# A change to a kernel

A Trainium2 kernel in raw Bass. Each change is traced through the code before it is run; then its result is given, and at the end why.

## The inputs

From the reference program:

~~~python
D_MODEL = 1024
BATCH = 1
SEQ = 1024
DEPTH = 1
DEC_BATCH = 8
DEC_SEQ = 16
PAST_LEN = 256
CHUNK = 64
EPS = 1e-6
SSM_HEADS = 32
SSM_HEADDIM = 64
D_INNER = SSM_HEADS * SSM_HEADDIM
D_STATE = 128
SSM_GROUPS = 8
HEADS_PER_GROUP = SSM_HEADS // SSM_GROUPS
CONV_W = 4
CONV_DIM = D_INNER + 2 * SSM_GROUPS * D_STATE
GROUP_NORM_DIM = D_INNER // SSM_GROUPS
N_HEADS = 16
N_KV = 4
HEAD_DIM = 64
Q_PER_KV = N_HEADS // N_KV
WINDOW = 128
WIN_CHUNKS = WINDOW // CHUNK
ATTN_DIM = N_HEADS * HEAD_DIM
KV_DIM = N_KV * HEAD_DIM
ATTN_SCALE = HEAD_DIM ** -0.5
PEER_HEADS = 8
N_KEYS = 128
N_EXPERTS = N_KEYS * N_KEYS
PEER_TOPK = 16
D_KEY = 256
D_HALF = D_KEY // 2
PEER_BLOCK = 256
OFF_XBC = D_INNER
OFF_DT = OFF_XBC + CONV_DIM
OFF_Q = OFF_DT + SSM_HEADS
OFF_K = OFF_Q + ATTN_DIM
OFF_V = OFF_K + KV_DIM
OFF_GATE = OFF_V + KV_DIM
IN_DIM = OFF_GATE + 2 * D_MODEL
kernel_name = "hybrid_ssd_swa_peer_stream_step"
~~~

The reference program's inputs, by name, type and shape:

~~~text
x_prompt: float32 [1, 1024, 1024]
x_sample: float32 [8, 16, 1024]
cache_attn_k: float32 [1, 8, 128, 4, 64]
cache_attn_v: float32 [1, 8, 128, 4, 64]
state_conv: float32 [1, 8, 3, 4096]
state_ssm: float32 [1, 8, 32, 64, 128]
c_prompt: float32 [1, 1024]
c_sample: float32 [8, 1024]
ada_w: float32 [1, 1024, 6144]
ada_b: float32 [1, 6144]
norm1_g: float32 [1, 1024]
w_in: float32 [1, 1024, 9760]
conv_w: float32 [1, 4, 4096]
conv_b: float32 [1, 4096]
dt_bias: float32 [1, 32]
a_log: float32 [1, 32]
d_skip: float32 [1, 32]
ssm_norm_g: float32 [1, 2048]
attn_sinks: float32 [1, 16]
w_branch_ssm: float32 [1, 2048, 1024]
w_branch_attn: float32 [1, 1024, 1024]
w_out: float32 [1, 1024, 1024]
norm2_g: float32 [1, 1024]
peer_wq: float32 [1, 1024, 2048]
peer_keys: float32 [1, 8, 2, 128, 128]
peer_u: float32 [1, 16384, 1024]
peer_v: float32 [1, 16384, 1024]
final_g: float32 [1024]
~~~

## The kernel

This version passes the check below. Parts that the changes do not touch are left out, as marked.

~~~python
import concourse.bass as bass
from concourse import mybir
from contextlib import ExitStack
P = 128
D = 1024
KD = D // P
SEQ = 1024
NB, TS = 8, 16
T = SEQ + NB * TS
NT = T // P
HALF = P // 2
NC_ = 1 + NB
# ... lines 13 to 15 left out
CW = T // 3
# ... lines 17 to 23 left out
H, HD, N = 32, 64, 128
G, R = 8, 4
INNER, CONV = H * HD, H * HD + 2 * G * N
TAPS = 4
NKV, QH, DH = 4, 4, 64
# ... lines 29 to 32 left out
MZ, MG, MQ, MK, MX = INNER // P, 2 * D // P, ATTN // P, KV // P, CONV // P
TZ, TG, TQ = 0, MZ, MZ + MG
# ... lines 35 to 43 left out
ds = bass.ds
START = 1
AHEAD = 1
C_ID, C_ONE, C_TRI, C_STRI, C_NEG, C_AM, C_IOTA, C_BM = 0, 128, 256, 512, 768, 1024, 1280, 1408
C_N = C_BM + NB
L_ID, L_ONE, L_IOTA, L_N = 0, P, 2 * P, 3 * P
class Steps:
    def __init__(self, eng, sem, per_turn=0, turn=0, before=0):
        self.eng, self.sem, self.per_turn, self.turn = eng, sem, per_turn, turn
        self.before = self.n = before
    def step(self, ins):
        ins.then_inc(self.sem, 1)
        self.n += 1
    def wait(self):
        self.eng.wait_ge(self.sem, self.turn * self.per_turn + self.n + START)
    def link(self, ins):
        self.step(ins)
        self.wait()
    def close(self):
        assert self.n - self.before == self.per_turn, (self.n - self.before, self.per_turn)
# ... lines 64 to 70 left out
    def sb(name, shape, dt=F32):
        return ctx.enter_context(nc.sbuf_tensor(name, shape, dt))
    def pb(name, shape):
        return ctx.enter_context(nc.psum_tensor(name, shape, F32))
    def sem(name, n=None, at=START):
        got = [nc.alloc_semaphore(name if n is None else f"{name}{i}") for i in range(n or 1)]
        held.extend(got)
        for s in got:
            if at:
                starter = (nc.gpsimd, nc.vector, nc.scalar, nc.sync)[s.num % 4]
                starter.sem_inc(s, at)
        return got[0] if n is None else got
# ... lines 83 to 90 left out
    for which, at in ((0, KD), (1, 4 * KD)):
# ... lines 92 to 103 left out
        sb, pb, sem = open_(nc, ctx)
        c, w = sb("cond", [P, KD, NC_]), sb("ada_ring", [P, 2, MB, KD, P])
        cs, bias, g1 = per["cond"], per["ada_b"], per["norm_g"]
        conds = sb("fr_conds", [NC_, M, P])
        x, out = sb("n1_x", [P, KD, T]), sb("n1_out", [P, 2, T])
        sq, total, rs = sb("n1_sq", [P, 2, T]), sb("n1_total", [P, T]), sb("n1_rs", [P, NT])
# ... lines 110 to 112 left out
        w_in, mm, copied, x_in = sem("fr_w_in", 2), sem("fr_mm", 2), sem("fr_copied", 2), sem("fr_x_in", KD)
        squared, added, summed, rooted, rec_r, spread_r = (sem("fr_" + n) for n in ("squared", "added", "summed", "rooted", "rec", "spread"))
        turned, mod_r, normed, moved, hi_r, lo_r, chain = (sem("fr_" + n) for n in ("turned", "mod", "normed", "moved", "hi", "lo", "chain"))
        first_in, first_hi, first_lo = sem("fr_first_in", 2), sem("fr_first_hi"), sem("fr_first_lo")
        block = begin(nc, ctx)
        ident, ones = per["const"][:, C_ID:C_ID + P], per["const"][:, C_ONE:C_ONE + P]
# ... lines 119 to 249 left out
SPLIT = ((0, 0), (0, 1), (1, 0))
# ... lines 251 to 258 left out
        last = product3_step(nc, ps, w, x, kt, k)
    return last
def phase_projection(nc, io, per, h, scr, vec, w, w2, ps):
# ... lines 262 to 267 left out
    with ExitStack() as ctx:
        sb, pb, sem = open_(nc, ctx)
# ... lines 270 to 296 left out
        w_in, mm = sem("pr_w_in", 2, at=START + 16), [sem("pr_mm0", at=START + 1), sem("pr_mm1")]
# ... lines 298 to 372 left out
                last = nc.tensor.transpose(pv[:, b, at:at + NC_], mod_rows[m % 2][:, m // 2], per["const"][0:NC_, C_ID:C_ID + NC_])
# ... lines 374 to 442 left out
        def _(dve):
# ... lines 444 to 482 left out
            def convolve(i, more):
                ch = Steps(dve, chains, 12, i, before=1)
                for s in range(2):
# ... lines 486 to 496 left out
                    for j in range(TAPS):
                        for _, src, dst in views:
                            if j == 0:
                                ins = nc.vector.tensor_scalar(dst(bufs[0]), src(0), cwt[:, s, 0:1], cwt[:, s, TAPS:TAPS + 1], ALU.mult, ALU.add)
                            else:
                                ins = nc.vector.scalar_tensor_tensor(out=dst(bufs[j]), in0=src(j), scalar=cwt[:, s, j:j + 1], in1=dst(bufs[j - 1]), op0=ALU.mult, op1=ALU.add)
# ... lines 503 to 510 left out
            with dve.Fori(0, XT - 1) as i:
                convolve(i, True)
            convolve(XT - 1, False)
            decays_to_end()
def ssd_groups(nc, io, per, scr, vec, h):
    LAST = NT - 1
    CH = 18
    W = R * HD
# ... lines 519 to 524 stand in the diff
        h0 = sb("sd_h0", [P, NB, W])
        hp = sb("sd_h", [P, W])
        vg = sb("sd_vec", [P, 2, 4, NT, R])
        skip, gain = sb("sd_skip", [P, G, 2]), sb("sd_gain", [P, G, 2])
        sg = sb("sd_skip_gain", [P, 2, 2, 2])
        y, rs = sb("sd_y", [P, 2, 2, T]), sb("sd_rs", [P, NT])
        sq = zT
# ... lines 532 to 538 stand in the diff
        psR = pb("sd_psR", [P, 2, 512])
        psF = pb("sd_psF", [P, 512])
        fw, fw2 = sb("sd_gate_w", [P, KD, P]), [sb("sd_gate_w_" + n, [P, 2, KD, P], F32R) for n in ("hi", "lo")]
        fo = sb("sd_gate_out", [P, 2, CW])
        fw_in, fw_hi, fw_lo = sem("sd_fw_in"), sem("sd_fw_hi", 2), sem("sd_fw_lo", 2)
        f_mm, f_out, f_st = sem("sd_f_mm"), sem("sd_f_out"), sem("sd_f_st", 2)
        x_in, z_in, h_in = sem("sd_in", 2), sem("sd_z_in"), sem("sd_h_in")
        small = sem("sd_small")
        vg_ready = sem("sd_vg", 2)
# ... lines 548 to 555 stand in the diff
        block = begin(nc, ctx)
# ... lines 557 to 616 stand in the diff
                pe.wait_ge(xdt_r[q], u + START)
                pe.wait_ge(bk_r[q], u + START)
                pe.wait_ge(mt_r[q], u + START)
                for j in range(2):
                    nc.tensor.transpose(psT[:, q, j * P:(j + 1) * P], xT[:, s, j, at], ident)
                nc.tensor.transpose(psT[:, q, 2 * P:3 * P], bT[:, s, at], ident)
                mm(psT[:, q, 3 * P:4 * P], bT[:, s, at], cT[:, s, at], start=True, stop=True).then_inc(tr[q], 1)
                pq, n = previous(i, s, c)
                pe.wait_ge(seg_r[pq], n + START)
                pe.wait_ge(ea_r[pq], n + START)
# ... lines 627 to 648 stand in the diff
                pe.wait_ge(y_read[q], u + START)
                pe.wait_ge(h_done[q], u + START)
                if c == LAST:
                    pe.wait_ge(h_in, i * 32 + (s + 1) * 16 + START)
                elif c > 0:
                    pq, n = previous(i, s, c)
                    pe.wait_ge(h_done[pq], n + START)
                for r in range(R):
                    o = psY[HD * (r % 2):HD * (r % 2) + HD, q, (r // 2) * P:(r // 2 + 1) * P]
                    if c == LAST:
                        for b in range(NB):
                            t = slice(b * TS, (b + 1) * TS)
                            mm(o[:, t], h0[:, b, r * HD:(r + 1) * HD], cts[:, q, r, t], start=(b == 0), stop=False, skip_group_check=True)
                    elif c > 0:
# ... lines 663 to 687 stand in the diff
                pe.wait_ge(rec_r, g + 1 + START)
                for n in range(first, end):
                    a, w = COLS[n]
                    if n >= 2:
                        pe.wait_ge(used_r, g * NV + n - 1 + START)
# ... lines 693 to 721 stand in the diff
                    act.wait_ge(f_mm, g * 2 * PIECES - (1 - j) * PIECES + START)
                nc.scalar.copy(fw2[0][:, j], fw[:]).then_inc(fw_hi[j], 1)
            def take_gates(i, s, n):
                g, b = i * 2 + s, n % 2
                act.wait_ge(f_mm, g * 2 * PIECES + n + 1 + START)
                act.wait_ge(f_st[b], (g * PIECES + n // 2) * 16 + START)
                nc.scalar.copy(fo[:, b], psF[:, 0:CW]).then_inc(f_out, 1)
                act.wait_ge(f_out, g * 2 * PIECES + n + 1 + START)
                m, at = n // PIECES, slice(n % PIECES * CW, (n % PIECES + 1) * CW)
                act.dma_start(scr["plain"][ds(g * 2 + (TG + m), 1), :, at].rearrange("m p t -> p (m t)"), fo[:, b]).then_inc(f_st[b], 16)
# ... lines 732 to 772 stand in the diff
            for s in range(2):
                act.wait_ge(y_st[s], G // 2 * 16 + START)
            act.wait_ge(hs_st, G * 16 + START)
            act.wait_ge(hp_st, G * 16 + START)
        @block.gpsimd
        def _(pool):
# ... lines 779 to 786 stand in the diff
                            pool.wait_ge(x_in[s], i * 64 + 64 + START)
                        nc.gpsimd.tensor_tensor(cts[:, q], cT[:, s, at].unsqueeze(1).to_broadcast([P, R, P]), ea[:, q], ALU.mult).then_inc(cts_r[q], 1)
# ... lines 789 to 796 stand in the diff
                v.reciprocal(rs[:], rs[:]).then_inc(rec_r, 1)
            def normalize(i, s, n):
                g = i * 2 + s
                a, w = COLS[n]
# ... lines 801 to 806 stand in the diff
                ins.then_inc(used_r, 1)
# ... lines 808 to 914 stand in the diff
def phase_attention(nc, io, per, scr):
    SCALE = DH ** -0.5
    LAST = NT - 1
    K2 = 2 * P
    with ExitStack() as ctx:
        sb, pb, sem = open_(nc, ctx)
        qT, kT = sb("at_qT", [DH, 2, QH, T]), sb("at_kT", [DH, 2, T])
# ... lines 922 to 932 left out
        psT = pb("at_psT", [P, 2, QH * P])
        psO = pb("at_psO", [P, 2, QH * P])
        small, qk_in, kv_in, qs_r = sem("at_small"), sem("at_qk_in", 2), sem("at_kv_in", 2), sem("at_qsr", 2)
        s_r, m_r, nm_r, es_r, p_r, pn_r, pt_r, ptc_r, o_r, oc_r = (
            sem("at_" + n, 2) for n in ("sr", "mr", "nmr", "esr", "pr", "pnr", "ptr", "ptcr", "or", "ocr"))
        chain, o_st, copied = sem("at_chain"), sem("at_ost", 2), sem("at_kout")
# ... lines 939 to 1105 left out
                    def normalize(c):
                        q, u = tile_(s, c)
                        u = i * NT + u
                        ks = columns(c)
                        n = ks.stop - ks.start
                        dve.wait_ge(p_r[q], u + 1 + START)
                        dve.wait_ge(es_r[q], u + 1 + START)
                        ch.link(vv.tensor_tensor(den[:, q], den[:, q], es[:, q], ALU.add))
                        ch.link(vv.reciprocal(den[:, q], den[:, q]))
                        vv.tensor_tensor(pr[:, q, :, ks], pr[:, q, :, ks], den[:, q].unsqueeze(2).to_broadcast([P, QH, n]), ALU.mult).then_inc(pn_r[q], 1)
# ... lines 1116 to 1130 left out
        sb, pb, sem = open_(nc, ctx)
# ... lines 1132 to 1136 left out
        x_in, x_hi, x_lo, m_hi, m_lo = sem("br_x_in", 2), sem("br_x_hi"), sem("br_x_lo"), sem("br_m_hi"), sem("br_m_lo")
        w_in, w_hi, w_lo, mm, ex_in, opened, scaled, done, stored, gate_r = (
            sem("br_" + n, 2) for n in ("w_in", "w_hi", "w_lo", "mm", "ex_in", "opened", "scaled", "done", "stored", "gate_r"))
        squared, added, summed, rooted = (sem("br_" + n) for n in ("squared", "added", "summed", "rooted"))
        block = begin(nc, ctx)
        ones = per["const"][:, C_ONE:C_ONE + P]
        sq, total = x_new[:, 0], x_new[:, 1]
# ... lines 1144 to 1146 left out
        plain = lambda array, m: array[ds(m, 1)].rearrange("m p t -> p (m t)")
# ... lines 1148 to 1251 left out
            def step(j, i, s, after):
                pe.wait_ge(w_lo[s], i + (j * HALF_T + 1) + START)
                pe.wait_ge(scaled[s], i + j * HALF_T + START)
                for k in range(KD):
                    if j < 3:
                        pe.wait_ge(x_lo, j * KD + k + 1 + START)
                    else:
                        pe.wait_ge(m_lo, k + 1 + START)
                    for a, b in SPLIT:
                        for c in range(3):
                            last = nc.tensor.matmul(ps[:, s, c, 0:CW], w[a][:, s, k], x[j % 2][b][:, k, c * CW:(c + 1) * CW],
                                                    start=(k == 0 and (a, b) == SPLIT[0]), stop=(k == KD - 1 and (a, b) == SPLIT[-1]))
                last.then_inc(mm[s], 1)
# ... lines 1265 to 1279 left out
            def add_squares(m):
                dve.wait_ge(squared, m + 1 + START)
                if m > 1:
                    dve.wait_ge(added, m - 1 + START)
                v.tensor_tensor(total, total, sq, ALU.add).then_inc(added, 1)
# ... lines 1285 to 1335 left out
def phase_peer(nc, io, per, scr):
    with ExitStack() as ctx:
        per = dict(per, late=ctx.enter_context(nc.sbuf_tensor("late_const", [P, L_N], F32)))
        hd = [ctx.enter_context(nc.sbuf_tensor("hd_" + n, [P, KD, TD], F32R)) for n in ("hi", "lo")]
        rows = ctx.enter_context(nc.sbuf_tensor("h_rows", [P, ST, D], F32))
        at = ctx.enter_context(nc.sbuf_tensor("picked_at", [P, ST, HK], U32))
# ... lines 1342 to 1354 left out
        sb, pb, sem = open_(nc, ctx)
        x, out = sb("n2_x", [P, KD, T]), sb("n2_out", [P, 2, T])
        rps, pst = pb("n2_rstd", [P, TB]), pb("n2_pst", [P, 2, ST, P])
        late_in, x_in = sem("n2_late_in"), sem("n2_x_in", KD)
        spread_r, normed, chain, moved, scaled, made, rest, turned, kept = (
            sem("n2_" + n) for n in ("spread", "normed", "chain", "moved", "scaled", "made", "rest", "turned", "kept"))
# ... lines 1361 to 1448 left out
        sb, pb, sem = open_(nc, ctx)
# ... lines 1450 to 1465 left out
        k_in, w_hi, w_lo, mm, q_r, sc_mm, sc_r, done = (sem("pk_" + n, HALVES) for n in ("kin", "whi", "wlo", "mm", "qr", "scmm", "scr", "done"))
        chain, e_in, e_out, out_r, w_in = (sem("pk_" + n) for n in ("chain", "ein", "eout", "outr", "win"))
        tr, copied, ru_out = sem("pk_tr", 2), sem("pk_copied", 2), sem("pk_ruout", 2)
# ... lines 1469 to 1472 left out
        def tile_of(n, s, k):
            return ((n - 1) * 2 + s) * TURNS + k, k % RING, ((n - 1) * 2 + s) * (TURNS // RING) + k // RING
# ... lines 1475 to 1702 left out
    S = 4
    US, UP = NBAT // S, NBAT // 2
    with ExitStack() as ctx:
        sb, pb, sem = open_(nc, ctx)
# ... lines 1707 to 1711 left out
        hot_r, weighed, weighed_too, mm = (sem("gt_" + n, S) for n in ("hot", "weighed", "weighed_too", "mm"))
# ... lines 1713 to 1805 left out
        sb, pb, sem = open_(nc, ctx)
        acc_g = sb("ex_acc_rows", [P, ST, D])
        x_first = u[:].rearrange("p e k c -> p (e k c)")[:, 0:T].unsqueeze(1)
        fg, x_in, early_r = sb("fo_g", [P, KD]), sem("fo_xin", KD), sem("ex_early")
# ... lines 1810 to 1839 left out
                def load_gate(g):
                    for e in range(E):
                        sp.wait_ge(gated[e], g * GB + START)
                    sp.dma_start(gate[:].rearrange("p h e t -> p (h e t)"), scr["gate"][:, ds(g, 1)].rearrange("p g h e t -> p (g h e t)")).then_inc(gate_in, 16)
# ... lines 1844 to 2113 left out
        sb, pb, sem = open_(nc, ctx)
        x_rest = sb("fo_x", [P, KD - AHEAD, T])
        x = [x_first[:, k] for k in range(AHEAD)] + [x_rest[:, k] for k in range(KD - AHEAD)]
        sq, y, rstd = sb("fo_sq", [P, 2, T]), sb("fo_y", [P, KD, T]), sb("fo_rstd", [P, T])
        late = sb("fo_late", [P, 2, P])
        ps, pst = pb("fo_ps", [P, TB]), pb("fo_pst", [P, 2, ST * P])
        x_r, y_st, y_r = sem("fo_xr"), sem("fo_yst"), sem("fo_yr")
        turned, scaled = sem("fo_turned"), sem("fo_scaled")
        squared, summed, rooted, rec_r = (sem("fo_" + n) for n in ("sq", "sum", "root", "rec"))
        block = begin(nc, ctx)
        ident, ones = per["late"][:, L_ID:L_ID + P], per["late"][:, L_ONE:L_ONE + P]
# ... lines 2125 to 2179 left out
    io = dict(io, **outs)
    with ExitStack() as ctx:
        sb, pb, sem = open_(nc, ctx)
        dram = lambda name, shape: nc.dram_tensor(name, shape, F32, kind="Internal").ap()
        scr = {
            "plain": dram("scr_plain", [NPLAIN, P, T]), "xbc": dram("scr_xbc", [MX, P, T]),
            "vd": dram("scr_vd", [P, NT, KV + H]), "ynorm": dram("scr_ynorm", [INNER // P, P, T]),
            "attn": dram("scr_attn", [ATTN // P, P, T]), "merged": dram("scr_merged", [KD, P, T]), "branch": dram("scr_branch", [KD, P, T]),
            "x1": dram("scr_x1", [KD, P, T]), "gate": dram("scr_gate", [P, N_KEYS // GE, TD // HALF, GE, HALF]), "u_rows": dram("scr_u_rows", [N_KEYS * P, D]),
        }
        per = {"mod": sb("mod", [P, 6 * KD, NC_]), "rs2": sb("rs2", [P, NT]),
               "gain": sb("gain", [P, 2, KD, NC_]), "eps": sb("eps", [P, 1]),
               "cond": sb("cond_silu", [P, KD, NC_]), "ada_b": sb("ada_bias", [P, 6 * KD]), "norm_g": sb("norm_gains", [P, 2, KD])}
        nc.vector.memset(per["eps"][:], EPS)
        with nc.sbuf_tensor("const", [P, C_N], F32) as const:
# ... lines 2195 to 2243 left out
        "w_main": tiles(np.concatenate([cols(0, INNER), cols(off_g, 2 * D), cols(off_q, ATTN), cols(off_k, KV), cols(off_xbc, CONV)], 1)),
# ... lines 2245 to 2267 left out
    feed, io = {}, {}
    for name, v in arrays.items():
        feed["in_" + name] = np.ascontiguousarray(v)
        io[name] = nc.dram_tensor("in_" + name, feed["in_" + name].shape, F32, kind="ExternalInput").ap()
# ... lines 2272 to 2287 left out
~~~

## The check

Each version is built for the chip and then run in the instruction-level simulator with its race detector on. The run must end, and the outputs must be finite and agree with the reference within bounds. A version can fail by a data race, a semaphore race, a deadlock, NaN or inf, wrong values, a read of memory that it has not written, or a refusal by the build. The simulator fills memory that was never written with NaN and refuses most reads of bytes that still belong to an earlier tile.

## Change 1, to the kernel above

~~~diff
--- before.py
+++ after.py
@@ -519,6 +519,7 @@
     FP = KD * len(SPLIT)
     PIECES = T // CW
     F = FP * PIECES
+    PAIRS = NB // 2
     with ExitStack() as ctx:
         sb, pb, sem = open_(nc, ctx)
         xT, bT, cT, zT = sb("sd_xT", [P, 2, 2, T]), sb("sd_bT", [P, 2, T]), sb("sd_cT", [P, 2, T]), sb("sd_zT", [P, 2, T])
@@ -532,7 +533,8 @@
         xdt, xe, bk = sb("sd_xdt", [P, 2, W]), sb("sd_xe", [P, 2, W]), sb("sd_bk", [P, 2, N])
         seg, ea, cts = (sb("sd_" + n, [P, 2, R, P]) for n in ("seg", "ea", "cts"))
         dec = mt = seg
-        xeb = sb("sd_xeb", [P, 2, W])
+        xe_own, bk_own, ea_own = sb("sd_xe_own", [P, W]), sb("sd_bk_own", [P, N]), sb("sd_ea_own", [P, NB, R])
+        bkb = sb("sd_bkb", [P, 2, 2, N])
         psT = pb("sd_psT", [P, 2, 512])
         psA = pb("sd_psA", [P, 512])
         psY = pb("sd_psY", [P, 2, 512])
@@ -548,8 +550,8 @@
         tr, cum = sem("sd_tr", 2), sem("sd_cum", 2)
         xdt_r, bk_r, seg_r, ea_r, dec_r, mt_r, cts_r = (sem("sd_" + n, 2) for n in ("xdtr", "bkr", "segr", "ear", "decr", "mtr", "ctsr"))
         y_r, s_r, y_read, h_done = (sem("sd_" + n, 2) for n in ("yr", "sr", "yread", "hdone"))
-        xeb_r, sb_r, sb_done = (sem("sd_" + n, 2) for n in ("xebr", "sbr", "sbdone"))
-        sq_r, var_r, root_r, rec_r, spread_r, used_r = (sem("sd_" + n) for n in ("sqr", "varr", "rootr", "recr", "spreadr", "usedr"))
+        bkb_r, state_mm, state_mul, state_r = (sem("sd_" + n) for n in ("bkbr", "statemm", "statemul", "stater"))
+        sq_r, sum_r, var_r, root_r, rec_r, spread_r, used_r = (sem("sd_" + n) for n in ("sqr", "sumr", "varr", "rootr", "recr", "spreadr", "usedr"))
         y_out, y_st, hs_st, hp_st = sem("sd_yout", 2), sem("sd_yst", 2), sem("sd_hsst"), sem("sd_hpst")
         yg_r = sem("sd_yg")
         chain = sem("sd_chain")
@@ -557,60 +559,66 @@
         ident, ones = per["const"][:, C_ID:C_ID + P], per["const"][:, C_ONE:C_ONE + P]
         tri = [per["const"][:, C_TRI + n * P:C_TRI + (n + 1) * P] for n in range(2)]
         neg = [per["const"][:, C_NEG + n * P:C_NEG + (n + 1) * P] for n in range(2)]
-        def chunk(s, c):
+        def chunk(i, s, c):
             k = s * NT + c
-            return k % 2, k // 2, int(c == LAST), slice(c * P, (c + 1) * P)
+            return k % 2, i * (CH // 2) + k // 2, int(c == LAST), slice(c * P, (c + 1) * P)
         def previous(i, s, c):
             k = s * NT + c - 1
             return k % 2, i * (CH // 2) + k // 2 + 1
-        SEMS_OF = (NB // 2, NB // 2 - 1)
-        def sample_states_done(eng, i, s):
-            q, u, _, _ = chunk(s, LAST)
-            for e in range(2):
-                eng.wait_ge(sb_done[e], (i * 2 + s + 1) * SEMS_OF[e] + START)
-            eng.wait_ge(h_done[q], i * (CH // 2) + u + 1 + START)
         FINAL = (G // 2 - 1, 1)
         NV = len(COLS)
-        SPREAD = {3: (0, 2), 4: (2, NV)}
-        USED = {3: 0, 4: 1, 5: 2}
-        TAKEN = {4: 0, 7: 1}
-        IN_CHUNK = 8
-        IN_CHUNKS = IN_CHUNK * (LAST - 2)
-        IN_ROWS = (2 * F - IN_CHUNKS) // NB
+        GATES = {0: 0, 1: 1, 3: 2, 5: 3, 6: 4, 7: 5}
+        STATES = {1: (0,), 2: (1, 2), 3: (3,)}
+        MASKS = {0: (0, 1), 1: (2,), 2: (3,)}
+        VAR_AT, SPREAD, USED = 4, {5: (0, 2), 6: (2, NV)}, {5: (0, 1), 6: (2,)}
         def over_groups(eng, group):
-            group(0, 0, None)
-            group(0, 1, (0, 0))
-            with eng.Fori(1, G // 2) as i:
-                group(i, 0, (i - 1, 1))
-                group(i, 1, (i, 0))
+            group(0, 0, None, (0, 1))
+            group(0, 1, (0, 0), (1, 0))
+            with eng.Fori(1, G // 2 - 1) as i:
+                group(i, 0, (i - 1, 1), (i, 1))
+                group(i, 1, (i, 0), (i + 1, 0))
+            group(G // 2 - 1, 0, (G // 2 - 2, 1), (G // 2 - 1, 1))
+            group(G // 2 - 1, 1, (G // 2 - 1, 0), None)
+        def after_step(i, s, c, nxt):
+            return (i, s, c + 1) if c < LAST else (nxt + (0,) if nxt else None)
         @block.sync
         def _(sp):
+            tile_of = lambda src, m: src[ds(m, 1)].rearrange("m p t -> p (m t)")
+            def load_x(i, s):
+                g = i * 2 + s
+                for j in range(2):
+                    sp.dma_start(xT[:, s, j], tile_of(scr["xbc"], g * 2 + j)).then_inc(x_in[s], 16)
+                sp.dma_start(bT[:, s], tile_of(scr["xbc"], g + INNER // P)).then_inc(x_in[s], 16)
+                sp.dma_start(cT[:, s], tile_of(scr["xbc"], g + (INNER // P + G))).then_inc(x_in[s], 16)
+            def load_gate(i, s, j):
+                sp.dma_start(fw[:], io["w_main"][ds((i * 2 + s) * 2 + (TG + j), 1)].rearrange("m p k c -> p (m k) c")).then_inc(fw_in, 16)
+            def group(i, s, before, nxt):
+                g = i * 2 + s
+                sp.wait_ge(fw_lo[0], g + 1 + START)
+                load_gate(i, s, 1)
+                if nxt:
+                    if before:
+                        sp.wait_ge(yg_r, g + START)
+                    load_x(*nxt)
+                    sp.wait_ge(fw_lo[1], g + 1 + START)
+                    load_gate(*nxt, 0)
+                if before:
+                    sp.wait_ge(var_r, g + START)
+                for j in range(2):
+                    sp.dma_start(zT[:, j], tile_of(scr["plain"], g * 2 + (TZ + j))).then_inc(z_in, 16)
+                if before:
+                    sp.wait_ge(hs_st, g * 16 + START)
+                sp.dma_start(h0[:], io["ssm_in"][ds(g, 1)].rearrange("g n b w -> n (g b) w")).then_inc(h_in, 16)
+            load_x(0, 0)
             sp.dma_start(skip[:], io["d_skip"][:]).then_inc(small, 16)
             sp.dma_start(gain[:], io["ssm_g"][:]).then_inc(small, 16)
-            with sp.Fori(0, G // 2) as i:
-                for s in range(2):
-                    g = i * 2 + s
-                    sp.wait_ge(y_out[s], i + START)
-                    tile_of = lambda src, m: src[ds(m, 1)].rearrange("m p t -> p (m t)")
-                    for j in range(2):
-                        sp.dma_start(xT[:, s, j], tile_of(scr["xbc"], g * 2 + j)).then_inc(x_in[s], 16)
-                    sp.dma_start(bT[:, s], tile_of(scr["xbc"], g + INNER // P)).then_inc(x_in[s], 16)
-                    sp.dma_start(cT[:, s], tile_of(scr["xbc"], g + (INNER // P + G))).then_inc(x_in[s], 16)
-                    sp.wait_ge(fw_lo[1], g + START)
-                    sp.dma_start(fw[:], io["w_main"][ds(g * 2 + TG, 1)].rearrange("m p k c -> p (m k) c")).then_inc(fw_in, 16)
-                    sp.wait_ge(hs_st, g * 16 + START)
-                    sp.dma_start(h0[:], io["ssm_in"][ds(g, 1)].rearrange("g n b w -> n (g b) w")).then_inc(h_in, 16)
-                    sp.wait_ge(fw_lo[0], g + 1 + START)
-                    sp.dma_start(fw[:], io["w_main"][ds(g * 2 + (TG + 1), 1)].rearrange("m p k c -> p (m k) c")).then_inc(fw_in, 16)
-                    sp.wait_ge(var_r, g + START)
-                    for j in range(2):
-                        sp.dma_start(zT[:, j], tile_of(scr["plain"], g * 2 + (TZ + j))).then_inc(z_in, 16)
+            load_gate(0, 0, 0)
+            over_groups(sp, group)
         @block.tensor
         def _(pe):
             mm = nc.tensor.matmul
             def prepare(i, s, c):
-                q, u, ms, at = chunk(s, c)
-                u = i * (CH // 2) + u
+                q, u, ms, at = chunk(i, s, c)
                 if c == 0:
                     pe.wait_ge(x_in[s], i * 64 + 64 + START)
                     pe.wait_ge(vg_ready[s], i + 1 + START)
@@ -627,22 +635,19 @@
                 for r in range(R):
                     last = mm(psA[:, r * P:(r + 1) * P], vg[:, s, 0, c, r:r + 1].to_broadcast([P, P]), tri[ms], start=True, stop=True)
                 last.then_inc(cum[q], 1)
-            def gates(i, s, first, end):
-                g = i * 2 + s
-                for f in range(first, end):
-                    n, p = f // FP, f % FP
-                    j, k, (a, b) = n // PIECES, p // len(SPLIT), SPLIT[p % len(SPLIT)]
-                    at = slice(n % PIECES * CW, (n % PIECES + 1) * CW)
-                    if f % F == 0:
-                        pe.wait_ge(fw_lo[j], g + 1 + START)
-                    if p == 0:
-                        pe.wait_ge(f_out, g * 2 * PIECES + n + START)
-                    last = mm(psF[:, 0:CW], fw2[a][:, j, k], h[b][:, k, at], start=(p == 0), stop=(p == FP - 1))
-                    if p == FP - 1:
-                        last.then_inc(f_mm, 1)
+            def gates(i, s, n):
+                g, j = i * 2 + s, n // PIECES
+                at = slice(n % PIECES * CW, (n % PIECES + 1) * CW)
+                if n % PIECES == 0:
+                    pe.wait_ge(fw_lo[j], g + 1 + START)
+                pe.wait_ge(f_out, g * 2 * PIECES + n + START)
+                for k in range(KD):
+                    for a, b in SPLIT:
+                        last = mm(psF[:, 0:CW], fw2[a][:, j, k], h[b][:, k, at],
+                                  start=(k == 0 and (a, b) == SPLIT[0]), stop=(k == KD - 1 and (a, b) == SPLIT[-1]))
+                last.then_inc(f_mm, 1)
             def scan(i, s, c):
-                q, u, ms, at = chunk(s, c)
-                u = i * (CH // 2) + u
+                q, u, ms, at = chunk(i, s, c)
                 pe.wait_ge(mt_r[q], u + 1 + START)
                 pe.wait_ge(xdt_r[q], u + 1 + START)
                 pe.wait_ge(cts_r[q], u + 1 + START)
@@ -663,25 +668,27 @@
                         mm(o, hp[:, r * HD:(r + 1) * HD], cts[:, q, r], start=True, stop=False)
                     last = mm(o, xdt[:, q, r * HD:(r + 1) * HD], mt[:, q, r], start=(c == 0), stop=True, skip_group_check=(c == LAST))
                 last.then_inc(y_r[q], 1)
-                pe.wait_ge(bk_r[q], u + 1 + START)
                 if c < LAST:
+                    pe.wait_ge(bk_r[q], u + 1 + START)
                     mm(psY[:, q, 256:512], bk[:, q], xe[:, q], start=True, stop=True).then_inc(s_r[q], 1)
-                    return
-                for b in range(NB):
-                    e, n = b % 2, b // 2
-                    pe.wait_ge(xeb_r[e], i * NB + s * (NB // 2) + n + 1 + START)
-                    if n == 0:
-                        pe.wait_ge(used_r, (i * 2 + s) * NV + START)
-                    pe.wait_ge(sb_done[e], (i * 2 + s) * SEMS_OF[e] + n + START)
-                    last = mm(psR[:, e, 0:W], bk[:, q], xeb[:, e], start=True, stop=True)
-                    last.then_inc(s_r[q] if b == NB - 1 else sb_r[e], 1)
-                    gates(i, s, IN_CHUNKS + b * IN_ROWS, IN_CHUNKS + (b + 1) * IN_ROWS if b < NB - 1 else 2 * F)
+                else:
+                    pe.sem_inc(s_r[q], 1)
+            def states(i, s, p):
+                g, n = i * 2 + s, (i * 2 + s) * PAIRS + p
+                pe.wait_ge(bkb_r, n + 1 + START)
+                if p < 2:
+                    pe.wait_ge(used_r, g * NV + START)
+                else:
+                    pe.wait_ge(state_r, n - 1 + START)
+                for e in range(2):
+                    last = mm(psR[:, p % 2, e * W:(e + 1) * W], bkb[:, p % 2, e], xe_own[:], start=True, stop=True)
+                last.then_inc(state_mm, 1)
             def variances(i, s):
-                pe.wait_ge(sq_r, i * 2 + s + 1 + START)
-                sample_states_done(pe, i, s)
+                g = i * 2 + s
+                pe.wait_ge(sum_r, g + 1 + START)
+                pe.wait_ge(state_r, (g + 1) * PAIRS + START)
                 for c in range(NT):
-                    for j in range(2):
-                        last = mm(psR[:, 0, c:c + 1], sq[:, j, c * P:(c + 1) * P], ones[:, 0:1], start=(j == 0), stop=(j == 1))
+                    last = mm(psR[:, 0, c:c + 1], sq[:, 0, c * P:(c + 1) * P], ones[:, 0:1], start=True, stop=True)
                 last.then_inc(var_r, 1)
             def spread(i, s, first, end):
                 g = i * 2 + s
@@ -693,29 +700,67 @@
                     for t in range(w // P):
                         last = mm(psR[:, n % 2, t * P:(t + 1) * P], rs[:, a // P + t:a // P + t + 1].to_broadcast([P, P]), ident, start=True, stop=True)
                     last.then_inc(spread_r, 1)
-            def group(i, s, before):
-                prepare(i, s, 0)
+            def group(i, s, before, nxt):
                 for c in range(NT):
-                    if c < LAST:
-                        prepare(i, s, c + 1)
-                        if 0 < c < LAST - 1:
-                            gates(i, s, (c - 1) * IN_CHUNK, c * IN_CHUNK)
+                    following = after_step(i, s, c, nxt)
+                    if following:
+                        prepare(*following)
+                    if before:
+                        for p in STATES.get(c, ()):
+                            states(*before, p)
+                        if c == VAR_AT:
+                            variances(*before)
+                        if c in SPREAD:
+                            spread(*before, *SPREAD[c])
+                    if c in GATES:
+                        gates(i, s, GATES[c])
                     scan(i, s, c)
-                    if before and c == 0:
-                        variances(*before)
-                    if before and c in SPREAD:
-                        spread(*before, *SPREAD[c])
+            prepare(0, 0, 0)
             over_groups(pe, group)
+            for p in range(PAIRS):
+                states(*FINAL, p)
             variances(*FINAL)
             spread(*FINAL, 0, NV)
         @block.scalar
         def _(act):
+            def decays(i, s, c):
+                q, u, ms, at = chunk(i, s, c)
+                act.wait_ge(tr[q], u + 1 + START)
+                act.wait_ge(s_r[q], u + START)
+                act.wait_ge(xdt_r[q], u + 1 + START)
+                nc.scalar.copy(bk_own[:] if c == LAST else bk[:, q], psT[:, q, 2 * P:3 * P]).then_inc(bk_r[q], 1)
+                act.wait_ge(cum[q], u + 1 + START)
+                act.wait_ge(cts_r[q], u + START)
+                act.wait_ge(h_done[q], u + START)
+                act.wait_ge(seg_r[q], u + 1 + START)
+                nc.scalar.activation(ea[:, q].rearrange("p r l -> p (r l)"), psA[:], ACT.Exp).then_inc(ea_r[q], 1)
+                act.wait_ge(mt_r[q], u + START)
+                for r in range(R):
+                    last = nc.scalar.activation(dec[:, q, r], seg[:, q, r], ACT.Exp, bias=vg[:, s, 1, c, r:r + 1])
+                last.then_inc(dec_r[q], 1)
+            def rows_of(i, s, p):
+                q, u, _, _ = chunk(i, s, LAST)
+                n = (i * 2 + s) * PAIRS + p
+                act.wait_ge(bk_r[q], u + 1 + START)
+                if n is not p or p >= 2:
+                    act.wait_ge(state_mm, n - 1 + START)
+                for e in range(2):
+                    b = 2 * p + e
+                    last = nc.scalar.activation(bkb[:, p % 2, e], bk_own[:], ACT.Copy, scale=per["const"][:, C_BM + b:C_BM + b + 1])
+                last.then_inc(bkb_r, 1)
+            def squares(i, s):
+                act.wait_ge(yg_r, i * 2 + s + 1 + START)
+                nc.scalar.activation(sq[:], y[:, s], ACT.Square).then_inc(sq_r, 1)
+            def store_states(i, s):
+                g = i * 2 + s
+                act.wait_ge(state_r, (g + 1) * PAIRS + START)
+                act.dma_start(io["ssm_sample"][ds(g, 1)].rearrange("g n b w -> n (g b) w"), h0[:]).then_inc(hs_st, 16)
             def roots(i, s):
                 g = i * 2 + s
                 act.wait_ge(var_r, g + 1 + START)
                 act.wait_ge(spread_r, g * NV + START)
                 nc.scalar.activation(rs[:], psR[:, 0, 0:NT], ACT.Sqrt, bias=per["eps"][:, 0:1], scale=1.0 / W).then_inc(root_r, 1)
-            def round_gate_weights(i, s, j, first):
+            def round_gate_weights(i, s, j, first=False):
                 g = i * 2 + s
                 act.wait_ge(fw_in, g * 32 + j * 16 + 16 + START)
                 if not first:
@@ -732,41 +777,43 @@
             def store_y(i, s):
                 act.wait_ge(y_out[s], i + 1 + START)
                 act.dma_start(scr["ynorm"][ds((i * 2 + s) * 2, 2)].rearrange("m p t -> p m t"), y[:, s]).then_inc(y_st[s], 16)
-            def group(i, s, before):
-                round_gate_weights(i, s, 0, before is None)
+            def store_last_state(i, s):
+                q, u, _, _ = chunk(i, s, LAST - 1)
+                act.wait_ge(h_done[q], u + 1 + START)
+                act.dma_start(io["ssm_prompt"][ds(i * 2 + s, 1)].rearrange("g n w -> n (g w)"), hp[:]).then_inc(hp_st, 16)
+            def group(i, s, before, nxt):
                 for c in range(NT):
-                    q, u, ms, at = chunk(s, c)
-                    u = i * (CH // 2) + u
-                    act.wait_ge(tr[q], u + 1 + START)
-                    act.wait_ge(s_r[q], u + START)
-                    act.wait_ge(xdt_r[q], u + 1 + START)
-                    nc.scalar.copy(bk[:, q], psT[:, q, 2 * P:3 * P]).then_inc(bk_r[q], 1)
-                    act.wait_ge(cum[q], u + 1 + START)
-                    act.wait_ge(cts_r[q], u + START)
-                    act.wait_ge(h_done[q], u + START)
-                    act.wait_ge(seg_r[q], u + 1 + START)
-                    nc.scalar.activation(ea[:, q].rearrange("p r l -> p (r l)"), psA[:], ACT.Exp).then_inc(ea_r[q], 1)
-                    act.wait_ge(mt_r[q], u + START)
-                    for r in range(R):
-                        last = nc.scalar.activation(dec[:, q, r], seg[:, q, r], ACT.Exp, bias=vg[:, s, 1, c, r:r + 1])
-                    last.then_inc(dec_r[q], 1)
-                    if c == 2:
+                    following = after_step(i, s, c, nxt)
+                    if following:
+                        decays(*following)
+                    if before:
+                        for p in MASKS.get(c, ()):
+                            rows_of(*before, p)
+                        if c == 0:
+                            squares(*before)
+                        if c == VAR_AT:
+                            roots(*before)
+                            store_states(*before)
+                        if c == 7:
+                            store_y(*before)
+                    if c == 1:
                         round_gate_weights(i, s, 1, before is None)
-                    if before and c == 2:
-                        roots(*before)
-                    if c in TAKEN:
-                        take_gates(i, s, TAKEN[c])
-                    if before and c == 7:
-                        store_y(*before)
-                for n in range(len(TAKEN), 2 * PIECES):
-                    take_gates(i, s, n)
-                act.wait_ge(yg_r, i * 2 + s + 1 + START)
-                nc.scalar.activation(sq[:], y[:, s], ACT.Square).then_inc(sq_r, 1)
-                sample_states_done(act, i, s)
-                act.dma_start(io["ssm_sample"][ds(i * 2 + s, 1)].rearrange("g n b w -> n (g b) w"), h0[:]).then_inc(hs_st, 16)
-                act.dma_start(io["ssm_prompt"][ds(i * 2 + s, 1)].rearrange("g n w -> n (g w)"), hp[:]).then_inc(hp_st, 16)
+                    if c == 6 and nxt:
+                        round_gate_weights(*nxt, 0)
+                    if c in GATES:
+                        take_gates(i, s, GATES[c])
+                    if c == LAST:
+                        store_last_state(i, s)
+            round_gate_weights(0, 0, 0, True)
+            decays(0, 0, 0)
             over_groups(act, group)
+            for p in range(2):
+                rows_of(*FINAL, p)
+            squares(*FINAL)
+            for p in range(2, PAIRS):
+                rows_of(*FINAL, p)
             roots(*FINAL)
+            store_states(*FINAL)
             store_y(*FINAL)
             for b in range(2):
                 act.wait_ge(f_st[b], G * PIECES * 16 + START)
@@ -779,8 +826,7 @@
             with pool.Fori(0, G // 2) as i:
                 for s in range(2):
                     for c in range(NT):
-                        q, u, ms, at = chunk(s, c)
-                        u = i * (CH // 2) + u
+                        q, u, ms, at = chunk(i, s, c)
                         pool.wait_ge(ea_r[q], u + 1 + START)
                         pool.wait_ge(y_r[q], u + START)
                         if c == 0:
@@ -789,8 +835,7 @@
         @block.vector
         def _(dve):
             v = nc.vector
-            PER = 2 * (2 + (LAST - 1) + NB)
-            dve.wait_ge(small, 32 + START)
+            PER = 2 * (2 + (LAST - 1))
             def reciprocals(i, s):
                 g = i * 2 + s
                 dve.wait_ge(root_r, g + 1 + START)
@@ -801,6 +846,7 @@
                 dve.wait_ge(spread_r, g * NV + n + 1 + START)
                 if n == 0:
                     dve.wait_ge(yg_r, g + 1 + START)
+                    dve.wait_ge(sq_r, g + 1 + START)
                 for j in range(2):
                     ins = v.scalar_tensor_tensor(out=y[:, s, j, a:a + w], in0=y[:, s, j, a:a + w], scalar=sg[:, s, 1, j:j + 1],
                                                  in1=psR[:, n % 2, 0:w], op0=ALU.mult, op1=ALU.mult)
@@ -808,107 +854,118 @@
                 if n == NV - 1:
                     dve.wait_ge(used_r, (g + 1) * NV + START)
                     dve.sem_inc(y_out[s], 1)
-            def rest_of_gate_weights(g, j):
-                dve.wait_ge(fw_hi[j], g + 1 + START)
+            def rest_of_gate_weights(i, s, j):
+                dve.wait_ge(fw_hi[j], i * 2 + s + 1 + START)
                 v.tensor_tensor(fw2[1][:, j], fw[:], fw2[0][:, j].bitcast(F32), ALU.subtract).then_inc(fw_lo[j], 1)
-            def group(ch, i, s, last):
+            def add_squares(i, s):
+                dve.wait_ge(sq_r, i * 2 + s + 1 + START)
+                v.tensor_tensor(sq[:, 0], sq[:, 0], sq[:, 1], ALU.add).then_inc(sum_r, 1)
+            def scalars_of(ch, i, s):
                 g = i * 2 + s
                 v.tensor_copy(vg[:, s].rearrange("p k t r -> p (k t r)"), vec[:, ds(g, 1)].rearrange("p g k t r -> p (g k t r)")).then_inc(vg_ready[s], 1)
-                ch.link(v.tensor_copy(sg[:, s, 0], skip[:, ds(g, 1)].rearrange("p g j -> p (g j)")))
+                ch.step(v.tensor_copy(sg[:, s, 0], skip[:, ds(g, 1)].rearrange("p g j -> p (g j)")))
                 ch.link(v.tensor_copy(sg[:, s, 1], gain[:, ds(g, 1)].rearrange("p g j -> p (g j)")))
                 dve.wait_ge(vg_ready[s], i + 1 + START)
-                dve.wait_ge(x_in[s], i * 64 + 64 + START)
-                dve.wait_ge(y_st[s], i * 16 + START)
-                def before(c):
-                    q, u, ms, at = chunk(s, c)
-                    u = i * (CH // 2) + u
-                    scaled = lambda out, kind: v.tensor_tensor(
-                        out[:, q].rearrange("p (r d) -> p r d", d=HD), psT[:, q, 0:W].rearrange("p (r d) -> p r d", d=HD),
-                        vg[:, s, kind, c].unsqueeze(2).to_broadcast([P, R, HD]), ALU.mult)
-                    dve.wait_ge(cum[q], u + 1 + START)
-                    dve.wait_ge(y_r[q], u + START)
-                    v.tensor_tensor(seg[:, q], psA[:].rearrange("p (r l) -> p r l", r=R),
-                                    neg[ms].unsqueeze(1).to_broadcast([P, R, P]), ALU.add).then_inc(seg_r[q], 1)
-                    dve.wait_ge(tr[q], u + 1 + START)
-                    dve.wait_ge(s_r[q], u + START)
-                    scaled(xdt, 2)
-                    scaled(xe, 3).then_inc(xdt_r[q], 1)
-                def masked(c):
-                    q, u, ms, at = chunk(s, c)
-                    u = i * (CH // 2) + u
-                    dve.wait_ge(dec_r[q], u + 1 + START)
-                    dve.wait_ge(bk_r[q], u + 1 + START)
-                    dve.wait_ge(y_r[q], u + START)
-                    v.tensor_tensor(mt[:, q], dec[:, q], psT[:, q, 3 * P:4 * P].unsqueeze(1).to_broadcast([P, R, P]), ALU.mult).then_inc(mt_r[q], 1)
-                def after(c):
-                    q, u, ms, at = chunk(s, c)
-                    u = i * (CH // 2) + u
-                    dve.wait_ge(y_r[q], u + 1 + START)
-                    if c < LAST:
-                        dve.wait_ge(s_r[q], u + 1 + START)
-                    for j in range(2):
-                        ins = v.scalar_tensor_tensor(out=y[:, s, j, at], in0=xT[:, s, j, at], scalar=sg[:, s, 0, j:j + 1],
-                                                     in1=psY[:, q, j * P:(j + 1) * P], op0=ALU.mult, op1=ALU.add)
-                    ins.then_inc(y_read[q], 1)
-                    if c == 0:
-                        dve.wait_ge(hp_st, g * 16 + START)
-                        v.tensor_copy(hp[:], psY[:, q, 256:512]).then_inc(h_done[q], 1)
-                    elif c < LAST:
-                        hv = hp[:].rearrange("p (r d) -> p r d", d=HD)
-                        pq, n = previous(i, s, c)
-                        dve.wait_ge(h_done[pq], n + START)
-                        ch.link(v.tensor_tensor(hv, hv, ea[:, q, :, P - 1:P].to_broadcast([P, R, HD]), ALU.mult))
-                        v.tensor_tensor(hp[:], hp[:], psY[:, q, 256:512], ALU.add).then_inc(h_done[q], 1)
-                    else:
-                        dve.wait_ge(xdt_r[q], u + 1 + START)
-                        dve.wait_ge(h_in, g * 16 + 16 + START)
-                        def rows_of(b):
-                            e, n = b % 2, b // 2
-                            dve.wait_ge(sb_r[e], g * SEMS_OF[e] + n + START)
-                            v.tensor_scalar(xeb[:, e], xe[:, q], per["const"][:, C_BM + b:C_BM + b + 1], None, ALU.mult).then_inc(xeb_r[e], 1)
-                        def update(b):
-                            e, n = b % 2, b // 2
-                            hv = h0[:, b].rearrange("p (r d) -> p r d", d=HD)
-                            ch.link(v.tensor_tensor(hv, hv, ea[:, q, :, b * TS + TS - 1:(b + 1) * TS].to_broadcast([P, R, HD]), ALU.mult))
-                            if b < NB - 1:
-                                dve.wait_ge(sb_r[e], g * SEMS_OF[e] + n + 1 + START)
-                            else:
-                                dve.wait_ge(s_r[q], u + 1 + START)
-                            v.tensor_tensor(h0[:, b], h0[:, b], psR[:, e, 0:W], ALU.add).then_inc(h_done[q] if b == NB - 1 else sb_done[e], 1)
-                        rows_of(0)
-                        for b in range(NB):
-                            if b < NB - 1:
-                                rows_of(b + 1)
-                            update(b)
-                before(0)
-                masked(0)
-                for c in range(NT):
-                    if c < LAST:
-                        before(c + 1)
-                    after(c)
-                    if c < LAST:
-                        masked(c + 1)
-                    if last and c == 2:
-                        reciprocals(*last)
-                    if last and c in USED:
-                        normalize(*last, USED[c])
-                    if c == 0:
-                        rest_of_gate_weights(g, 0)
-                    if c == 4:
-                        rest_of_gate_weights(g, 1)
-                q, u, _, _ = chunk(s, LAST)
-                dve.wait_ge(y_read[q], i * (CH // 2) + u + 1 + START)
+            def before_scan(i, s, c):
+                q, u, ms, at = chunk(i, s, c)
+                scaled = lambda out, kind: v.tensor_tensor(
+                    out.rearrange("p (r d) -> p r d", d=HD), psT[:, q, 0:W].rearrange("p (r d) -> p r d", d=HD),
+                    vg[:, s, kind, c].unsqueeze(2).to_broadcast([P, R, HD]), ALU.mult)
+                dve.wait_ge(cum[q], u + 1 + START)
+                dve.wait_ge(y_r[q], u + START)
+                v.tensor_tensor(seg[:, q], psA[:].rearrange("p (r l) -> p r l", r=R),
+                                neg[ms].unsqueeze(1).to_broadcast([P, R, P]), ALU.add).then_inc(seg_r[q], 1)
+                dve.wait_ge(tr[q], u + 1 + START)
+                dve.wait_ge(s_r[q], u + START)
+                if c == LAST:
+                    dve.wait_ge(state_mm, (i * 2 + s) * PAIRS + START)
+                scaled(xdt[:, q], 2)
+                scaled(xe_own[:] if c == LAST else xe[:, q], 3).then_inc(xdt_r[q], 1)
+            def masked(i, s, c):
+                q, u, ms, at = chunk(i, s, c)
+                dve.wait_ge(dec_r[q], u + 1 + START)
+                dve.wait_ge(bk_r[q], u + 1 + START)
+                dve.wait_ge(y_r[q], u + START)
+                v.tensor_tensor(mt[:, q], dec[:, q], psT[:, q, 3 * P:4 * P].unsqueeze(1).to_broadcast([P, R, P]), ALU.mult).then_inc(mt_r[q], 1)
+            def after_scan(ch, i, s, c):
+                q, u, ms, at = chunk(i, s, c)
+                g = i * 2 + s
+                dve.wait_ge(y_r[q], u + 1 + START)
+                if c == 0:
+                    dve.wait_ge(x_in[s], i * 64 + 64 + START)
+                    dve.wait_ge(y_st[s], i * 16 + START)
+                for j in range(2):
+                    ins = v.scalar_tensor_tensor(out=y[:, s, j, at], in0=xT[:, s, j, at], scalar=sg[:, s, 0, j:j + 1],
+                                                 in1=psY[:, q, j * P:(j + 1) * P], op0=ALU.mult, op1=ALU.add)
+                ins.then_inc(y_read[q], 1)
+                if c == LAST:
+                    dve.wait_ge(ea_r[q], u + 1 + START)
+                    v.tensor_copy(ea_own[:].unsqueeze(3), ea[:, q].rearrange("p r (b t) -> p b r t", t=TS)[:, :, :, TS - 1:TS]).then_inc(h_done[q], 1)
+                    return
+                dve.wait_ge(s_r[q], u + 1 + START)
+                if c == 0:
+                    dve.wait_ge(hp_st, g * 16 + START)
+                    v.tensor_copy(hp[:], psY[:, q, 256:512]).then_inc(h_done[q], 1)
+                else:
+                    hv = hp[:].rearrange("p (r d) -> p r d", d=HD)
+                    pq, n = previous(i, s, c)
+                    dve.wait_ge(h_done[pq], n + START)
+                    ch.link(v.tensor_tensor(hv, hv, ea[:, q, :, P - 1:P].to_broadcast([P, R, HD]), ALU.mult))
+                    v.tensor_tensor(hp[:], hp[:], psY[:, q, 256:512], ALU.add).then_inc(h_done[q], 1)
+            def update_states(i, s, p):
+                g, n = i * 2 + s, (i * 2 + s) * PAIRS + p
+                q, u, _, _ = chunk(i, s, LAST)
+                if p == 0:
+                    dve.wait_ge(h_in, g * 16 + 16 + START)
+                    dve.wait_ge(h_done[q], u + 1 + START)
+                pair = h0[:, 2 * p:2 * p + 2]
+                hv = pair.rearrange("p b (r d) -> p b r d", d=HD)
+                v.tensor_tensor(hv, hv, ea_own[:, 2 * p:2 * p + 2].unsqueeze(3).to_broadcast([P, 2, R, HD]), ALU.mult).then_inc(state_mul, 1)
+                dve.wait_ge(state_mul, n + 1 + START)
+                dve.wait_ge(state_mm, n + 1 + START)
+                both = pair.rearrange("p b w -> p (b w)")
+                v.tensor_tensor(both, both, psR[:, p % 2], ALU.add).then_inc(state_r, 1)
+            def gated(i, s):
+                g = i * 2 + s
+                q, u, _, _ = chunk(i, s, LAST)
+                dve.wait_ge(y_read[q], u + 1 + START)
                 dve.wait_ge(z_in, g * 32 + 32 + START)
                 v.tensor_tensor(y[:, s], y[:, s], zT[:], ALU.mult).then_inc(yg_r, 1)
-            ch = Steps(dve, chain, PER, 0)
-            group(ch, 0, 0, None)
-            group(ch, 0, 1, (0, 0))
-            ch.close()
-            with dve.Fori(1, G // 2) as i:
-                ch = Steps(dve, chain, PER, i)
-                group(ch, i, 0, (i - 1, 1))
-                group(ch, i, 1, (i, 0))
-                ch.close()
+            def group(i, s, before, nxt):
+                ch = Steps(dve, chain, PER, i, before=2 + s * PER // 2)
+                for c in range(NT):
+                    following = after_step(i, s, c, nxt)
+                    if following:
+                        before_scan(*following)
+                    after_scan(ch, i, s, c)
+                    if following:
+                        masked(*following)
+                    if before:
+                        if c == 1:
+                            add_squares(*before)
+                        for p in STATES.get(c, ()):
+                            update_states(*before, p)
+                        if c == VAR_AT:
+                            reciprocals(*before)
+                        for n in USED.get(c, ()):
+                            normalize(*before, n)
+                    if c == 3:
+                        rest_of_gate_weights(i, s, 1)
+                    if c == 7 and nxt:
+                        rest_of_gate_weights(*nxt, 0)
+                        scalars_of(ch, *nxt)
+                    if c == LAST:
+                        gated(i, s)
+            dve.wait_ge(small, 32 + START)
+            scalars_of(Steps(dve, chain), 0, 0)
+            rest_of_gate_weights(0, 0, 0)
+            before_scan(0, 0, 0)
+            masked(0, 0, 0)
+            over_groups(dve, group)
+            for p in range(PAIRS):
+                update_states(*FINAL, p)
+                if p == 1:
+                    add_squares(*FINAL)
             reciprocals(*FINAL)
             for n in range(NV):
                 normalize(*FINAL, n)
~~~

### Trace

1. Hunks in order.
 - `PAIRS = NB // 2` = 4.
 - `xeb` is replaced by `xe_own`, `bk_own`, `ea_own` and `bkb`.
 - Semaphores `xeb_r`, `sb_r`, `sb_done` go; `bkb_r`, `state_mm`, `state_mul`, `state_r`, `sum_r` come.
 - `chunk` takes `i`. New schedule tables appear, and `over_groups` passes `nxt`.
 - SP: loads are prefetched one group ahead (`xT`, `bT`, `cT`, `fw`, `zT`, `h0`).
 - PE: `gates` becomes one piece per call; `scan` at LAST does `pe.sem_inc(s_r[q], 1)`; `states` writes `psR`; `variances` reads only `sq[:, 0]`.
 - ACT: `decays`, `rows_of`, `squares`, `store_states` and `store_last_state` are regrouped.
 - Pool: index only.
 - DVE: `before_scan`, `masked`, `after_scan`, `update_states`, `add_squares`, `gated`; `PER` = 2*(2+7) = 18.

2. Counts. T = 1024+128 = 1152, NT = 9, LAST = 8. `chunk` gives k = 0..17 per pair of groups, with nine turns of each q. At i=0, s=0, c=8: q=0, u=4. At s=1, c=0: q=1, u=4. At i=1, c=0: q=0, u=9. `previous` at s=0, c=0 has k=-1, giving q=1 and count 9i, which matches. These agree.

3. Does the DVE chain count hold? The opening `scalars_of` makes 2 steps. A group links at c=1..7 (7) and adds 2 in `scalars_of(ch, *nxt)`, so 9. `before=2 + s * PER // 2` gives 2, 11, then 20 = 18+2 at i=1. This closes.

4. Are the states' buffers ordered? For n = 4g+p, `rows_of` waits `state_mm` at n-1 before refilling `bkb[:, p % 2]`, so pair n-2 has been read. In group 0, `n is not p` is false and only p = 0, 1 skip the wait. `xe_own` is written before `xdt_r`; ACT waits `xdt_r` before `bk_own`, and `bkb_r` follows, so PE reads written bytes. Rewriting `xe_own` waits `state_mm` at g*PAIRS. `ea_own` is written under `h_done[q]`, and `update_states` at p=0 waits u+1. Rewriting `bk_own` follows ACT's own `state_r` wait in `store_states`. All closed.

5. `psR` is [P, 2, 512] fp32, one 2 KiB bank per index. Pair p fills both halves of bank p%2 with two `start=True` products that never accumulate, so the second clearing bits loses nothing. p=2 waits `state_r` at n-1 = pair 0 done. DVE's add waits `state_mm` for the whole pair. `variances` waits all four pairs, `spread` waits `rec_r`, and the next group's pairs 0 and 1 wait `used_r` at g*NV. Bank use is serialized here.

6. Can `pe.sem_inc(s_r[q], 1)` overtake the increment of chunk 6 on q? The scan at LAST first waits `h_done[q]` at u, and DVE raised that for chunk 6 only after `s_r`. That is closed.

7. Deadlock, a middle group. c=0: ACT makes masks 0 and 1. c=1: PE pair 0, DVE update 0, ACT mask 2 after pair 0. c=2: PE pairs 1 and 2, with pair 2 needing update 0 from c=1. c=3: PE pair 3, DVE update 3. c=4: variances, roots, reciprocals. c=5 and 6: spread and normalize. SP's `var_r` and `hs_st` waits are met after c=4, before `gated` at c=8 needs `z_in`. `round_gate_weights(*nxt, 0)` at c=6 needs `fw_lo[1]`, issued by DVE at c=3. No cycle shows.

8. `sq = zT`: `squares` waits `yg_r`, and the reload waits `var_r`. `normalize` waits `sq_r` before altering `y`. `load_x(*nxt)` waits `yg_r` of the group that used that half. `hp` at c=0 waits `hp_st` at g*16. The mask moved from `xe` to `bk` leaves the product over t unchanged. Semaphores fall by one; SBUF grows by 3712-2048 = 1664 bytes. `ea_own`'s copy has free shape [8, 4, 1] on both sides.

9. Where did the waits of the old `after(c)` go? It had:
`dve.wait_ge(y_r[q], u + 1 + START)`
`if c < LAST:`
`dve.wait_ge(s_r[q], u + 1 + START)`
and only then the two `scalar_tensor_tensor` that read `psY[:, q, j * P:(j + 1) * P]`. The new `after_scan` waits `y_r[q]`, reads `psY[:, q, 0:128]` and `psY[:, q, 128:256]`, and only after `ins.then_inc(y_read[q], 1)` reaches `dve.wait_ge(s_r[q], u + 1 + START)`.

10. What does PE do meanwhile? In `scan`, `last.then_inc(y_r[q], 1)` is followed for c < 8 by `pe.wait_ge(bk_r[q], u + 1 + START)` and
`mm(psY[:, q, 256:512], bk[:, q], xe[:, q], start=True, stop=True).then_inc(s_r[q], 1)`.
`psY` is [P, 2, 512] fp32, so q picks one 2 KiB bank: columns 0:256 and 256:512 share it, on all 128 partitions. The Trainium skill's PSUM page says a TensorE write and a VectorE read of one bank and quadrant collide even at disjoint columns, and that the hardware does not stall.

11. Does another edge order them? For group 0, c=0: q=0, u=0. PE's state product needs `bk_r[0]` at 1+START, already implied by `mt_r[0]`, because `masked` waited `bk_r`. So that wait is open and the product follows `y_r` at once. DVE's read needs `y_r[0]` at 1+START, `x_in[0]` at 64, which the products already imply, and `y_st[0]` at 0. Neither side waits for the other: PE does not wait `y_read[0]` at 1 before this product, and DVE does not wait `s_r[0]` before the read. Only DVE's read is released by `y_r[0]`; the product just follows in PE's program order.

12. Middle and last trips. At c=4 the pair is the same, without even the c=0 waits. At c=7, q=1 for s=0, the same. At c=8 there is no state product, so that trip is clean. The pair recurs eight times in each of eight groups.

13. Weighing. Schedule, counts, new buffers and values close. The moved `s_r` wait leaves DVE's `psY` read and PE's write to the other half of the bank unordered from the first chunk on. This comes before any output is compared and depends on no rare timing. Forecast: a PSUM bank conflict, reported as a race.

Verdict before the run: it fails with a data race (chance of passing: 6 in 100).

### Result

The version failed with a data race.

~~~text
PsumBankConflict: PSUM bank conflict (core 0): DVE READ(sd_psY) and the earlier PE WRITE(sd_psY) both use PSUM bank 3, partitions 0-31, and nothing orders them: the earlier instruction is PE instruction #4795 and engine DVE is only synchronized with PE instructions through #4794.
Prior Instruction I-2414 :  PE Matmult wait:S[sd_bkr0]>=2 out=[dt.float32@sd_psY_set+256:[[1024, 128], [1, 256]]] in=[dt.float32@sd_xe_set:[[512, 128], [1, 256]], dt.float32@sd_bk_set:[[256, 128], [1, 128]]] start_tensor_calc=True stop_tensor_calc=True tile_size=(128, 128) tile_position=(0, 0)  update:S[sd_sr0]++1
Current Instruction I-6873 : DVE TensorScalarPtr wait:S[sd_yst0]>=1 out=[dt.float32@sd_y_set:[[4608, 128], [1, 128]]] in=[dt.float32@sd_xT_set:[[4608, 128], [1, 128]], dt.float32@sd_skip_gain_set:[[8, 128], [1, 1]], dt.float32@sd_psY_set:[[1024, 128], [1, 128]]] op0=AluOpType.mult reverse0=False op1=AluOpType.add reverse1=False apply_transpose=False is_tensor_scalar_addr=False is_scalar_tensor_tensor=True is_tensor_tensor_scan=False negate_second_output=False 
~~~

## Trying a fix

Steps 9 to 11 found this: PE #4795 is the state product into columns 256:512 of `sd_psY`, bank 3, released by `sd_bkr0` at 2, while DVE is ordered only through #4794, the `y_r` product. For c < LAST, `s_r` must again be waited before either `psY` read.

~~~diff
--- before.py
+++ after.py
@@ -892,4 +892,6 @@
                 g = i * 2 + s
                 dve.wait_ge(y_r[q], u + 1 + START)
+                if c < LAST:
+                    dve.wait_ge(s_r[q], u + 1 + START)
                 if c == 0:
                     dve.wait_ge(x_in[s], i * 64 + 64 + START)
@@ -903,5 +905,4 @@
                     v.tensor_copy(ea_own[:].unsqueeze(3), ea[:, q].rearrange("p r (b t) -> p b r t", t=TS)[:, :, :, TS - 1:TS]).then_inc(h_done[q], 1)
                     return
-                dve.wait_ge(s_r[q], u + 1 + START)
                 if c == 0:
                     dve.wait_ge(hp_st, g * 16 + START)
~~~

With `s_r` awaited first, the state product has left the bank before DVE reads it, and the next product there waits for `y_read` and `h_done`. PE issues that product without needing `y_read` of the same chunk, so no cycle arises. Counts and space stay as they were. At LAST there is no product to await. The remaining risk is a second fault in the new group schedule that this early stop hid; none showed when the other banks and buffers were followed. Chance of passing: 85 in 100.

The patched version passed the check.

The run confirms that awaiting `s_r` before the reads removes the conflict and that no second fault follows in the simulator; the patched version was not run on a chip. The patch puts this one wait back where it stood before the change and leaves the rest of the change in place; the overlap that it ends is the fault itself. "must again be waited" is too strong: PE could instead wait for this chunk's `y_read[q]` before that product, an order that was not run.

## Why change 1 failed

The rule, from the Trainium skill's PSUM page and the message, is that two engines may not use one bank and quadrant unordered, even at disjoint columns. Before the change, the `s_r` wait under `if c < LAST:` in `after(c)` kept both `psY` reads behind the state product. The page measured status 1004 and wrong reads for such pairs, so on a chip an overlap of the two can end the run with that status and spoil the values that DVE reads; the kernel was not run on a chip.

The trace in hindsight. The forecast was right. Steps 9 to 11 decided it and hold: the old order of the waits, the shared bank, and the absence of any other edge. Step 11 even placed the pair where the message has it. Step 1 is false in one remark that the verdict does not rest on: SP loads `zT` and `h0` with the index g inside group g's own call, and `load_gate(i, s, 1)` is also the current group's, so only `load_x(*nxt)` and `load_gate(*nxt, 0)` run one group ahead. The counts hold on recount: `PER` 18, chain bases 2, 11 and 20, one semaphore fewer, 3712-2048 = 1664 bytes more. The patched version's pass in the simulator supports the closings of steps 3 to 8, since those schedules stand there unchanged. The trace named no second fault, and the run showed none. No deciding step rested on left-out lines.

To carry over. When a change moves a semaphore wait past a PSUM access, check whether that wait also kept another engine's access to the same bank and quadrant away from it, at whatever columns, and not only whether it guarded the data.
